# Transformer layer with RG-LRU branch, three-group attention, gating and per-layer embedding

A Trainium2 kernel in raw Bass, and a series of changes to it. Each change is traced through the code, then its result is given.

The sync queue loads weight pieces into the four slots of `raw`, and the pool queue splits each piece into a high and a low part in `ring`, counting `hi_cut` and `w_ready`; the tensor queue waits in `need(p)` and returns ring slots through `w_used`. A first phase computes the gated recurrence over ten channel blocks and spills its result to `y_dram`. A second phase runs 72 projection slots of eight matmul blocks each, then the gate slots. Every six blocks one attention step of a software pipeline over 96 tiles is inserted: the vector queue normalises and rotates, the sync queue turns the tile through DRAM, and the tensor, vector and scalar queues do scores, softmax and values. Later phases merge the three groups, mix the branches and add the per-layer embedding; counting semaphores order everything across queues, and `link` waits order dependent vector work.

## The inputs

The reference program's inputs, by name, type and shape:

~~~text
x: float32 [1, 1024, 1024]
p: float32 [1, 1, 1024, 256]
norm_mix: float32 [1, 1024]
w_in: float32 [1, 1024, 9728]
b_in: float32 [1, 9728]
conv_w: float32 [1, 4, 1280]
conv_b: float32 [1, 1280]
w_rg_a: float32 [1, 10, 128, 128]
b_rg_a: float32 [1, 1280]
w_rg_x: float32 [1, 10, 128, 128]
b_rg_x: float32 [1, 1280]
lru_lambda: float32 [1, 1280]
q_norm: float32 [1, 3, 128]
k_norm: float32 [1, 3, 128]
w_o_rnn: float32 [1, 1280, 1024]
w_o_att: float32 [1, 512, 1024]
w_out: float32 [1, 1024, 1024]
norm_ple: float32 [1, 1024]
w_ple_gate: float32 [1, 1024, 1024]
b_ple_gate: float32 [1, 1024]
w_ple: float32 [1, 256, 1024]
~~~

## The kernel

This version passes the check below. Parts that the changes do not touch are left out, as marked.

~~~python
from contextlib import ExitStack
import numpy as np
import concourse.bass as bass
from concourse import mybir
F32 = mybir.dt.float32
F32R = mybir.dt.float32r
ALU = mybir.AluOpType
ACT = mybir.ActivationFunctionType
P = 128
S = 1024
D = 1024
HALF = 512
NT = S // P
KD = D // P
RNN = 1280
NJ = RNN // P
CONV = 4
LRU_C = 8.0
HEADS = 4
GROUPS = 3
PLE = 256
KP = PLE // P
HD = 128
UNITS = GROUPS * HEADS
CHUNK = 4
CHUNKS = UNITS * 3 // CHUNK
SLOTS_Q = CHUNKS * NT
EPS = 1e-6
SCALE = float(HD) ** -0.5
MASKED = -1.0e30
CLASSES = (1, 4, 8)
QUAD = 32
QUADS = P // QUAD
OFF_Z_RNN = RNN
OFF_QKV = 2 * RNN
OFF_Z_ATT = OFF_QKV + GROUPS * 3 * HEADS * HD
OFF_GATES = OFF_Z_ATT + HEADS * HD
RNN_BLOCKS = 2 * KD + 2
PIECES_RNN = NJ * RNN_BLOCKS // 4
PIECES_QKV = CHUNKS * KD
PIECES_TAIL = (HEADS * KD + 2 * KD * KD + KD * HEADS + KD * NJ) // 4 + 2 * KD + 2 * (KD + KP)
RAW = 4
RING = 16
RING_Q = 12
FIRST_QKV = PIECES_RNN
FIRST_TAIL = FIRST_QKV + PIECES_QKV
PIECES = FIRST_TAIL + PIECES_TAIL
PIECES_Z = (2 * KD + HEADS) * KD // 4
FIRST_O = FIRST_TAIL + PIECES_Z
def ring_slot(p):
    if p < FIRST_QKV:
        return p % RING
    if p < FIRST_O:
        return (p - FIRST_QKV) % RING_Q
    return (p - FIRST_O) % RING
def slot_before(p):
    return max((o for o in range(p) if ring_slot(o) == ring_slot(p)), default=None)
Z_MAIN = [(kind, t, h) for kind, t in [("gate", t) for t in range(11)]
          + [("z", 0), ("gate", 11), ("z", 1), ("gate", 12), ("z", 2), ("gate", 13), ("z", 3)]
          + [("gate", t) for t in range(14, 16)] for h in range(2)]
TILES = UNITS * NT
FIRST_ORDER = (0, 2, 1, 3)
LAST_FIRST = 3
def rnn_done(n):
    return FIRST_ORDER.index(n) + 1 if n < 4 else n + 1
START = [("norm", t) for t in range(4)] + [("hn", n) for n in range(6)] + [("norm", 4), ("hn", 6), ("hn", 7)] \
    + [("norm", t) for t in range(5, NT)] + [("hn", n) for n in range(KD, 2 * KD)]
LAG_QK, LAG_ET, LAG_PV = 4, 5, 6
STEPS = TILES + LAG_PV
FIRST_STEP, STEP_BLOCKS = 90, 6
STEP_AT = {FIRST_STEP + STEP_BLOCKS * A: A for A in range(STEPS)}
def main_order():
    order = []
    for K in range(1, KD * (SLOTS_Q + len(Z_MAIN)) + 1):
        if K % KD == 0:
            order.append(("slot", K // KD - 1))
        if K in STEP_AT:
            order.append(("step", STEP_AT[K]))
    return order
MAIN_ORDER = main_order()
def loaded_after(G):
    if G < SLOTS_Q:
        c, s = divmod(G, NT)
        return FIRST_QKV + KD * (c + 1) + (KD // 2 if s < 2 else KD)
    return FIRST_TAIL + max(KD, G - SLOTS_Q + 11)
Q_STAT = 15
P_CUT = (2, 4)
WARM = 16
SOFTPLUS_AT = 12
N_A = 4 * NJ
N_Z = N_A + SLOTS_Q
N_O = N_Z + len(Z_MAIN)
N_W = N_O + 3 * 2 * KD
N_P = N_W + 2 * NT
def o_step(i):
    stage, r = divmod(i, 2 * KD)
    h, d = divmod(r, KD) if stage == 2 else (r % 2, r // 2)
    return stage, d, h
def prev_tile(g, tile):
    lag = (1, HEADS, NT)[g]
    return tile - lag if tile >= lag else None
def has_prev(g, tile):
    return prev_tile(g, tile) is not None
def last_reader(g, tile):
    lag = (1, HEADS, NT)[g]
    return tile + lag if tile + lag < NT else tile
def stat_column(g):
    u, s = divmod(g, NT)
    return u * NT + 2 * (s % 4) + s // 4 if u // HEADS == 1 else g
PERM_FIRST, PERM_FREE = 19, 23
PERM_BLOCKS = [(h, i) for h in range(2) for i in range(2 * KD)]
PERM_PIECE = {FIRST_QKV + 2 * KD + RING_Q: 0, FIRST_QKV + 3 * KD + RING_Q: 1}
def part_of(u, x):
    g, h = divmod(u, HEADS)
    c, b = divmod(3 * h + x, CHUNK)
    return 3 * g + c, b
def parts_in(c):
    g, r = divmod(c, 3)
    return [(HEADS * g + (CHUNK * r + b) // 3, (CHUNK * r + b) % 3, b) for b in range(CHUNK)]
def chunk_sources(c):
    g, r = divmod(c, 3)
    u, col = HEADS * g + CHUNK * r // 3, CHUNK * r % 3 * HD
    width = 3 * HD - col
    return (u, col, width, 0), (u + 1, 0, HALF - width, width)
def raw_count(p):
    loads = [2 if FIRST_QKV <= o < FIRST_TAIL else 1 for o in range(p % RAW, p + 1, RAW)]
    return 16 * sum(loads)
def units_after(c):
    g, r = divmod(c, 3)
    return [HEADS * g + h for h in ((0,), (1, 2), (3,))[r]]
def std_count(u):
    return 3 * (u // HEADS) + (0, 1, 1, 2)[u % HEADS] + 1
def group_rows(stat, w, g, hd):
    first = (w * TILES + (g * HEADS + hd) * NT) * P
    classes = CLASSES[g]
    return bass.AP(stat.tensor, first, [[P // classes, NT], [NT * P // classes, classes], [1, P // classes]])
def class_rows(mw, g, hd):
    first = (g * HEADS + hd) * NT * P
    classes = CLASSES[g]
    return bass.AP(mw.tensor, first, [[P // classes, NT], [NT * P // classes, classes], [1, P // classes]])
def build_layer(nc, a):
    stack = ExitStack()
    with stack:
        def sem(name):
            return stack.enter_context(nc.semaphore(name))
        base = (nc.sbuf_base + 511) // 512 * 512
        def at(name, shape, dt, off):
            return nc.alloc_sbuf_tensor_at(name, shape, dt, offset=base + off)
        H, RW = 0, 69632
        R = RW + RAW * HALF * 4
        E = R + RING_Q * 2 * HALF * 4
        X = R + RING * 2 * HALF * 4
        C = X + 67584
        ident = at("ident", [P, P], F32, C)
        bias_in = at("bias_in", [P, 76], F32, C + 512)
        chan = at("chan", [P, 8, NJ], F32, C + 832)
        gain_mix = at("gain_mix", [P, KD], F32, C + 1152)
        eps_t = at("eps_t", [P, 1], F32, C + 1184)
# ... lines 159 to 161 left out
        half_x = at("half_x", [P, NT], F32, C + 1440)
        c_pos = at("c_pos", [P, NJ], F32, C + 1312)
        c_neg = at("c_neg", [P, NJ], F32, C + 1376)
        sp_t = at("sp_t", [P, 6, NJ], F32, X + 66560)
        tap_bias = at("tap_bias", [P, NJ], F32, X + 66816)
        hn = at("hn", [P, 2 * KD + 1, S], F32R, H)
        ring = at("ring", [P, RING, 2, HALF], F32R, R)
# ... lines 169 to 171 left out
        warm = at("warm", [P, HALF], mybir.dt.bfloat16, X + 57376)
        x_pad = at("x_pad", [P, 2, S + CONV], F32, X)
        xc = at("xc", [P, 2, S], F32, X + 8224)
        rbuf = at("rbuf", [P, S], F32, X + 16416)
        tbuf = at("tbuf", [P, S], F32, X + 20512)
        abuf = at("abuf", [P, S], F32, X + 24608)
        a2buf = at("a2buf", [P, S], F32, X + 28704)
        ibuf = at("ibuf", [P, 2, S], F32, X + 32800)
        sgbuf = at("sgbuf", [P, 2, S], F32, X + 40992)
        y_hi = at("y_hi", [P, S], F32R, X + 49664)
        y_lo = at("y_lo", [P, S], F32R, X + 53760)
        xc_hi = at("xc_hi", [P, S], F32R, X + 57856)
        xc_lo = at("xc_lo", [P, S], F32R, X + 61952)
        qkv = at("qkv", [P, 3, NT, CHUNK, HD], F32, E)
        qkT = at("qkT", [P, 2, S], F32, E + 49152)
        cossin = at("cossin", [P, NT, 3, HD // 2], F32, E + 57344)
        gain_qk = at("gain_qk", [P, 2, 2, HD], F32, E + 63488)
        masks = at("masks", [P, 3 * P], F32, E + 65536)
        qks = at("qks", [P, 2, 2, HD // 2], F32, E + 69120)
        qkr = at("qkr", [P, 2, 2, 2, HD // 2], F32, E + 70144)
        scores = at("scores", [P, 2, 2 * P], F32, E + 72192)
        probsT = at("probsT", [P, 2, 2 * P], F32, E + 74240)
        o_buf = at("o_buf", [P, 2, 2 * P], F32, E + 76288)
        neg_max = at("neg_max", [P, TILES], F32, E + 78336)
        den = at("den", [P, TILES], F32, E + 78720)
        ssq_qk = at("ssq_qk", [P, HEADS, NT, 2], F32, E + 79104)
        std_qk = at("std_qk", [P, HEADS, NT, 2], F32, E + 79360)
        rstd_qk = at("rstd_qk", [P, NT, 2], F32, E + 79616)
        bias_qkv = at("bias_qkv", [P, 2, HALF], F32, E + 79680)
        spare_first = at("spare_first", [P, 4, 2, P], F32, H)
        spare_last = at("spare_last", [P, 4, 2, P], F32, H + 65536)
        g_out = at("g_out", [P, 2, HALF], F32, H + 65536)
        o_in = at("o_in", [P, 2, S], F32, X)
        wt_in = at("wt_in", [P, 2, S], F32, X + 8192)
        att = at("att", [P, S], F32, X + 16384)
        z_buf = at("z_buf", [P, 2, S], F32, X + 20480)
        stats = at("stats", [96, 2, P], F32, X + 28672)
# ... lines 209 to 215 left out
        NA = 5
# ... lines 217 to 221 left out
        m_hi = at("m_hi", [P, KD, S], F32R, H)
        m_lo = at("m_lo", [P, KD, S], F32R, X)
        x2_off = [X + 49152, X + 53248, X + 57344, X + 61440, H + 32768, H + 36864, X + 32768, X + 36864]
        x2 = [at(f"x2_{t}", [P, D], F32, x2_off[t]) for t in range(NT)]
        xg = [at("xg0", [P, D], F32, X + 40960), at("xg1", [P, D], F32, H + 45056)]
        gain_ple = at("gain_ple", [P, D], F32, X + 45056)
        pT = at("pT", [P, KP, S], F32, H + 40960)
        pT_hi = at("pT_hi", [P, KP, S], F32R, H + 49152)
        pT_lo = at("pT_lo", [P, KP, S], F32R, H + 57344)
        bias_ple = at("bias_ple", [P, D], F32, H + 40960)
        fin = [at(f"fin{i}", [P, HALF], F32, (X + 65536, H + 65536, H + 67584)[i]) for i in range(3)]
        bank = [stack.enter_context(nc.psum_tensor(f"bank{i}", [P, HALF], F32)) for i in range(8)]
        def hn_part(w, k, h):
            return hn[:, 1 + 2 * k + w].rearrange("p (q h i) -> p h q i", q=4, h=2)[:, h]
        def perm_part(w, k, h):
            return hn[:, 2 * k + w].rearrange("p (c n i) -> p n c i", c=4, n=2)[:, h]
        def by_tile(t):
            return t.rearrange("p (q i) -> p q i", q=4)
        gains = bank[4][:, 0:2 * HD].rearrange("p (w d) -> p w d", w=2)
        qkn = bank[4][:, 2 * HD:4 * HD].rearrange("p (w a b) -> p w a b", w=2, a=2)
        def start_bank(n):
            return bank[(4, 5, 6, 7, 1, 3)[n % 6]]
        y_dram = nc.dram_tensor("y_dram", (NJ, 2, P, S), F32, kind="Internal").ap()
        o_dram = nc.dram_tensor("o_dram", (UNITS, P, S), F32, kind="Internal").ap()
        gate_dram = nc.dram_tensor("gate_dram", (2 * KD, P, S), F32, kind="Internal").ap()
        turn_dram = nc.dram_tensor("turn_dram", (4, 2 * QUADS, QUAD, QUADS, QUAD), F32, kind="Internal").ap()
        stat_dram = nc.dram_tensor("stat_dram", (2, TILES, P), F32, kind="Internal").ap()
        mw_dram = nc.dram_tensor("mw_dram", (GROUPS, HEADS * NT, P), F32, kind="Internal").ap()
        raw_in = [sem(f"raw_in{i}") for i in range(RAW)]
        hi_cut = sem("hi_cut")
        w_ready = sem("w_ready")
        w_used = sem("w_used")
        consts_in = sem("consts_in")
        chan_in = sem("chan_in")
        x_in = [sem(f"x_in{t}") for t in range(NT)]
        vec_step = sem("vec_step")
        act_step = sem("act_step")
        consts_set = sem("consts_set")
# ... lines 260 to 366 left out
        def token_order(t):
            return t.rearrange("p (i c) -> p c i", c=4)
        def class_order(t):
            return t.rearrange("p (c i) -> p c i", c=4)
        def chunk_bias(c):
            return bass.AP(a["bias_qkv"].tensor, c * HALF, [[0, P], [1, HALF]])
        block = stack.enter_context(nc.Block())
        @block.sync
        def _(sp):
            def load(s, src):
                sp.dma_start(raw[:, s], src).then_inc(raw_in[s], 16)
# ... lines 378 to 401 left out
            def turn_tile(g):
                r, s = g % 2, g % NT
                squares = turn_dram[g % 4]
                sp.wait_ge(qkr_done, g + 1)
                if g >= 4:
                    sp.wait_ge(qkT_in[r], 16 * ((g - 4) // 2 + 1))
                for i in range(QUADS):
                    sp.dma_start(squares[:, :, i].rearrange("b i j -> i b j"),
                                 qkr[i * QUAD:(i + 1) * QUAD, r].rearrange("p w a b -> p (w a b)").rearrange(
                                     "p (b j) -> p b j", j=QUAD)).then_inc(turn_out[r], 16)
                sp.wait_ge(turn_out[r], 16 * QUADS * (g // 2 + 1))
                if g >= NT:
                    old = g - NT
# ... lines 415 to 427 left out
        def _(pool):
            steps = [0]
            def pool_link(ins):
                steps[0] += 1
                ins.then_inc(pool_step, 1)
                pool.wait_ge(pool_step, steps[0])
            def softplus():
                G = nc.gpsimd
                pool.wait_ge(lam_ratio, 1)
                q, z, z2, sr, mx = (sp_t[:, i] for i in (2, 3, 4, 5, 0))
                pool_link(G.tensor_tensor(z2, z, z, ALU.mult))
                pool_link(G.tensor_scalar(sr, z2, 1.0 / 15, 1.0 / 13, ALU.mult, ALU.add))
                for odd in (11, 9, 7, 5, 3, 1):
                    pool_link(G.tensor_tensor(q, sr, z2, ALU.mult))
                    pool_link(G.tensor_scalar(sr, q, 1.0 / odd, None, ALU.add))
                pool_link(G.tensor_tensor(q, sr, z, ALU.mult))
                pool_link(G.tensor_scalar(mx, chan[:, 7], -1.0, 0.0, ALU.mult, ALU.max))
                pool_link(G.tensor_scalar(q, q, 2.0, None, ALU.mult))
                pool_link(G.tensor_tensor(sr, q, mx, ALU.add))
                pool_link(G.tensor_scalar(c_pos[:], sr, LRU_C, None, ALU.mult))
                G.tensor_scalar(c_neg[:], sr, -LRU_C, None, ALU.mult).then_inc(c_done, 1)
            nc.gpsimd.memset(warm[:], 0.0).then_inc(warm_set, 1)
            nc.gpsimd.memset(eps_t[:], EPS).then_inc(consts_set, 1)
            def lo_part(p):
                pool.wait_ge(hi_cut, p + 1)
                nc.gpsimd.tensor_tensor(ring[:, ring_slot(p), 1], raw[:, p % RAW],
                                        ring[:, ring_slot(p), 0].bitcast(F32), ALU.subtract).then_inc(w_ready, 1)
            def hi_part(p):
                nc.gpsimd.tensor_scalar(ring[:, ring_slot(p), 0], raw[:, p % RAW], 1.0, 1.0,
                                        ALU.mult, ALU.mult).then_inc(hi_cut, 1)
            def permute_hn(h):
                if h == 0:
                    pool.wait_ge(proj_done, N_A + PERM_FIRST + 1)
                    pool.wait_ge(qkv_done, NT)
                else:
                    pool.wait_ge(proj_done, N_A + PERM_FREE + 1)
                    pool.wait_ge(sq_done, PERM_FREE)
                for m in range(2 * KD * h, 2 * KD * (h + 1)):
                    i = PERM_BLOCKS[m][1]
                    if i:
                        pool.wait_ge(perm_done, m)
                    dst = hn[:, i].rearrange("p (c n q i) -> p n c q i", c=4, n=2, q=4)[:, h]
                    src = hn[:, 1 + i].bitcast(F32).rearrange("p (q n i c) -> p n c q i", q=4, n=2, c=4)[:, h]
                    nc.gpsimd.tensor_scalar(dst, src, 1.0, 1.0, ALU.mult, ALU.mult).then_inc(perm_done, 1)
            for p in range(PIECES):
                if p >= 1:
                    lo_part(p - 1)
                if p in PERM_PIECE:
                    permute_hn(PERM_PIECE[p])
                pool.wait_ge(raw_in[p % RAW], raw_count(p))
                if slot_before(p) is not None:
                    pool.wait_ge(w_used, slot_before(p) + 1)
                if p == FIRST_O:
                    pool.wait_ge(pv_done, TILES)
                if p == SOFTPLUS_AT:
                    softplus()
                hi_part(p)
            lo_part(PIECES - 1)
        @block.scalar
        def _(act):
            steps = [0]
            def act_link(ins):
                steps[0] += 1
                ins.then_inc(act_step, 1)
                act.wait_ge(act_step, steps[0])
            act.wait_ge(consts_set, 1)
            act_link(nc.scalar.activation(std_x[:, 0:1], eps_t[:], ACT.Sqrt))
            for what, i in START:
                if what == "norm":
                    act.wait_ge(x_in[i], 16)
                    act_link(nc.scalar.activation(x_junk[:], x_nat[:, i], ACT.Square, accum_out=ssq_x[:, i:i + 1]))
                    nc.scalar.activation(std_x[:, i:i + 1], ssq_x[:, i:i + 1], ACT.Sqrt, bias=eps_t[:],
                                         scale=1.0 / D).then_inc(x_std, 1)
# ... lines 501 to 514 left out
            def spill_y(j):
                act.wait_ge(y_cut, j + 1)
                act.dma_start(y_dram[j, 0], y_hi[:].bitcast(F32)).then_inc(y_out, 16)
                act.dma_start(y_dram[j, 1], y_lo[:].bitcast(F32)).then_inc(y_out, 16)
            for j in range(NJ + 1):
                if j >= 1:
                    i = j - 1
                    if i >= 2:
                        act.wait_ge(y_done, i - 1)
                    for h in range(2):
                        act.wait_ge(proj_done, rnn_done(4 * i + 2 + h))
                        nc.scalar.activation(sgbuf[:, i % 2, h * HALF:(h + 1) * HALF], bank[2 + h][:], ACT.Sigmoid,
                                             bias=bias_in[:, NJ + i:NJ + i + 1]).then_inc(z_sig, 1)
                if j < NJ:
                    if j >= 2:
# ... lines 530 to 539 left out
                if j >= 1:
# ... lines 541 to 547 left out
                    for h in range(2):
# ... lines 549 to 551 left out
                        nc.scalar.activation(ibuf[:, i % 2, hs], bank[6 + h][:], ACT.Sigmoid,
                                             bias=chan[:, 6, i:i + 1]).then_inc(rg_read, 1)
                    act.wait_ge(r_done, 2 * i + 2)
                    nc.scalar.activation(tbuf[:], rbuf[:], ACT.Tanh, scale=c_pos[:, i:i + 1])
# ... lines 556 to 561 left out
            spill_y(NJ - 1)
            act.wait_ge(y_done, NJ)
            act.dma_start(bias_qkv[:, 1], chunk_bias(1)).then_inc(bq_in[1], 16)
            def load_gains(g, n):
                act.dma_start(gain_qk[:, g % 2:g % 2 + n].rearrange("p g t d -> p (g t d)"),
                              a["gain_qk"][:, g * 2 * HD:(g + n) * 2 * HD].to_broadcast([P, n * 2 * HD])
                              ).then_inc(gq_in, 16)
# ... lines 569 to 571 left out
            def load_cossin(g, half):
                ts = slice(half * NT // 2, (half + 1) * NT // 2)
                old = slice(half, NT, 2) if g == 1 else ts
                act.dma_start(cossin[:, ts, 0:2], a["cossin"][g][:, old]).then_inc(cs_in[half], 16)
            def negate_sin(g, half):
                ts = slice(half * NT // 2, (half + 1) * NT // 2)
                act.wait_ge(cs_in[half], 16 * (g + 1))
                nc.scalar.activation(cossin[:, ts, 2], cossin[:, ts, 1], ACT.Copy, scale=-1.0).then_inc(cs_neg[half], 1)
            for half in range(2):
                load_cossin(0, half)
            def squares(T):
# ... lines 583 to 592 left out
                if s == NT - 1:
                    act.wait_ge(sq_done, T + 1)
                    units = units_after(c)
                    if units[-1] >= HEADS:
                        act.wait_ge(qkr_done, (units[-1] - HEADS) * NT + 1)
                    hs = slice(units[0] % HEADS, units[-1] % HEADS + 1)
                    nc.scalar.activation(std_qk[:, hs].rearrange("p u a b -> p (u a b)"),
                                         ssq_qk[:, hs].rearrange("p u a b -> p (u a b)"), ACT.Sqrt,
                                         bias=eps_t[:], scale=1.0 / HD).then_inc(std_done, 1)
                    if c + 2 < CHUNKS:
                        act.dma_start(bias_qkv[:, c % 2], chunk_bias(c + 2)
                                      ).then_inc(bq_in[c % 2], 16)
            def attention(A):
                if A == 0:
                    for half in range(2):
                        negate_sin(0, half)
                for half in range(2):
                    g, r = divmod(A - 1 + (NT // 2) * (1 - half), HEADS * NT)
                    if r == 0 and 1 <= g < GROUPS:
                        act.wait_ge(qkr_done, A - 1)
                        load_cossin(g, half)
                        if g == 2 and half == 0:
                            load_gains(2, 1)
                    if r == 1 and 1 <= g < GROUPS:
                        negate_sin(g, half)
                g = A - LAG_QK
                if 0 <= g < TILES:
                    grp, tile = g // (HEADS * NT), g % NT
                    c0 = 0 if has_prev(grp, tile) else P
                    col = stat_column(g)
                    act.wait_ge(max_done, g + 1)
                    nc.scalar.activation(scores[:, g % 2, c0:], scores[:, g % 2, c0:], ACT.Exp, scale=-1.0,
                                         bias=neg_max[:, col:col + 1], accum_out=den[:, col:col + 1]
                                         ).then_inc(exp_done, 1)
                g = A - LAG_ET
                if 0 <= g < TILES:
                    grp, tile = g // (HEADS * NT), g % NT
                    c0 = 0 if has_prev(grp, tile) else P
                    act.wait_ge(et_done, g + 1)
                    if g >= 2:
                        act.wait_ge(pv_done, g - 1)
                    nc.scalar.activation(probsT[:, g % 2, c0:], bank[6][:, c0:2 * P], ACT.Copy).then_inc(etc_done, 1)
                g = A - LAG_PV
                if 0 <= g < TILES:
                    pair, b = divmod(g, 2)
                    act.wait_ge(pv_done, g + 1)
                    if pair >= 2 and b == 0:
                        act.wait_ge(o_out[pair % 2], 16 * (pair // 2))
                    nc.scalar.activation(o_buf[:, pair % 2, b * P:(b + 1) * P], bank[7][:, 0:P],
                                         ACT.Copy).then_inc(ot_done, 1)
                    if b:
                        act.wait_ge(ot_done, g + 1)
                        u, s = divmod(g - 1, NT)
                        dst = o_dram[u, :, s * P:(s + 2) * P].rearrange("p (b q) -> p b q", b=2)
                        if u // HEADS == 1:
                            n, c = divmod(s, 4)
                            dst = o_dram[u].rearrange("p (c n q) -> p c n q", c=4, n=2)[:, c:c + 2, n]
                        act.dma_start(dst, o_buf[:, pair % 2].rearrange("p (b q) -> p b q", b=2)
                                      ).then_inc(o_out[pair % 2], 16)
            for what, G in MAIN_ORDER:
# ... lines 653 to 681 left out
                if q == Q_STAT + 5:
                    act.wait_ge(mw_out, 16 * (1 + 2 * HEADS))
                    for r in range(2):
                        act.wait_ge(o_out[r], 16 * TILES // 4)
                loads = range(0)
                if q == Q_STAT + 5:
# ... lines 688 to 806 left out
        def _(dve):
            steps = [0]
            def link(ins):
                steps[0] += 1
                ins.then_inc(vec_step, 1)
                dve.wait_ge(vec_step, steps[0])
            V = nc.vector
# ... lines 814 to 829 left out
            link(V.tensor_tensor(tap_bias[:], bias_in[:, 0:NJ], chan[:, CONV - 1], ALU.mult))
            V.tensor_tensor(tap_bias[:], tap_bias[:], chan[:, 4], ALU.add).then_inc(tap_set, 1)
            dve.wait_ge(lam_exp, 1)
            link(V.tensor_scalar(sp_t[:, 2], sp_t[:, 1], 2.0, None, ALU.add))
            link(V.reciprocal(sp_t[:, 4], sp_t[:, 2]))
            V.tensor_tensor(sp_t[:, 3], sp_t[:, 1], sp_t[:, 4], ALU.mult).then_inc(lam_ratio, 1)
            def take_qkv(T):
# ... lines 837 to 843 left out
                V.tensor_tensor(qkv[:, c % 3, s], by_tile(bank[(N_A + T) % 4][:]),
                                by_tile(bias_qkv[:, c % 2]) if c else spare_first[:, :, 0],
                                ALU.add).then_inc(qkv_done, 1)
            for j in range(NJ + 1):
                if j >= 1:
                    i = j - 1
                    for h in range(2):
                        dve.wait_ge(z_sig, 2 * i + 1 + h)
                        hs = slice(h * HALF, (h + 1) * HALF)
                        V.scalar_tensor_tensor(sgbuf[:, i % 2, hs], bank[2 + h][:], bias_in[:, NJ + i:NJ + i + 1],
                                               sgbuf[:, i % 2, hs], ALU.add, ALU.mult).then_inc(sz_done, 1)
                if j < NJ:
                    b = j % 2
                    for h in range(2):
                        hs = slice(h * HALF, (h + 1) * HALF)
                        def shifted(k):
                            return x_pad[:, b, k + h * HALF:k + (h + 1) * HALF]
# ... lines 861 to 874 left out
                if j >= 1:
                    i = j - 1
                    b = i % 2
                    dve.wait_ge(rg_read, 2 * i + 2)
                    link(V.tensor_tensor(ibuf[:, b], ibuf[:, b], xc[:, b], ALU.mult))
                    dve.wait_ge(a2_done, i + 1)
                    V.scalar_tensor_tensor(tbuf[:], a2buf[:], 1.0, tbuf[:], ALU.add, ALU.mult).then_inc(g_done, 1)
                    if j == NJ:
                        take_qkv(0)
# ... lines 884 to 897 left out
                    V.tensor_tensor(y_lo[:], ibuf[:, b], y_hi[:].bitcast(F32), ALU.subtract).then_inc(y_cut, 1)
            dve.wait_ge(y_cut, NJ)
            def merge_step(i):
                hd, g = divmod(i, GROUPS)
# ... lines 902 to 909 left out
                else:
                    link(V.tensor_tensor(o, o, w, ALU.mult))
                    if g == 1:
                        o4 = o.rearrange("p (c n i) -> p c n i", c=4, n=2)
                        a4 = att[:].rearrange("p (n i c) -> p c n i", c=4, n=2)
                        for n in range(2):
                            ins = V.tensor_tensor(a4[:, :, n], a4[:, :, n], o4[:, :, n], ALU.add)
                    else:
                        o4 = o.rearrange("p (c i) -> p c i", c=8)
                        a4 = att[:].rearrange("p (i c) -> p c i", c=8)
                        ins = V.tensor_tensor(a4, a4, o4, ALU.add)
                    ins.then_inc(ow_used, 1)
                    dve.wait_ge(ow_used, i + 1)
            def attention(A):
                g = A - LAG_QK
                if 0 <= g < TILES:
                    grp, tile = g // (HEADS * NT), g % NT
                    c0 = 0 if has_prev(grp, tile) else P
                    dve.wait_ge(qk_done, g + 1)
                    if g >= 2:
                        dve.wait_ge(et_done, g - 1)
                    V.tensor_tensor_reduce(out=scores[:, g % 2, c0:], in0=bank[5][:, c0:2 * P],
                                           in1=masks[:, c0:2 * P] if grp < 2 else masks[:, 2 * P:],
                                           scale=-SCALE,
                                           scalar=3.0e38, op0=ALU.add, op1=ALU.min,
                                           accum_out=neg_max[:, stat_column(g):stat_column(g) + 1]
                                           ).then_inc(max_done, 1)
                g = A
                if g < TILES:
                    u, s = divmod(g, NT)
                    grp = u // HEADS
                    if g == 0:
                        dve.wait_ge(acon_in, 32)
                        dve.wait_ge(y_out, 32 * NJ)
                    if s == 0:
                        dve.wait_ge(std_done, std_count(u))
                        link(V.reciprocal(rstd_qk[:].rearrange("p a b -> p (a b)"),
                                          std_qk[:, u % HEADS].rearrange("p a b -> p (a b)")))
                    if u % HEADS == 0 and s % (NT // 2) == 0:
                        dve.wait_ge(cs_neg[s // (NT // 2)], grp + 1)
                    if u % HEADS == 0 and s == 0:
                        dve.wait_ge(gq_in, 16 if grp < 2 else 32)
                        if g == 0:
                            dve.wait_ge(rg_read, 2 * NJ)
                        link(V.tensor_copy(gains, gain_qk[:, grp % 2]))
                    for w in range(2):
                        c, b = part_of(u, w)
                        ins = V.scalar_tensor_tensor(qkn[:, w].rearrange("p a b -> p (a b)"),
                                                     qkv[:, c % 3, s, b], rstd_qk[:, s, w:w + 1],
                                                     gains[:, w], ALU.mult, ALU.mult)
                    link(ins)
                    if g >= 1:
                        dve.wait_ge(qkr_done, g)
                    cs4 = cossin[:, s, 0].unsqueeze(1).unsqueeze(1).to_broadcast([P, 2, 2, HD // 2])
                    sn4 = cossin[:, s, 1:3].unsqueeze(1).to_broadcast([P, 2, 2, HD // 2])
                    V.tensor_tensor(qks[:, :, ::-1], qkn, sn4, ALU.mult)
                    link(V.tensor_tensor(qkn, qkn, cs4, ALU.mult))
                    link(V.tensor_tensor(qks[:], qkn, qks[:], ALU.add))
                    if g >= 2:
                        dve.wait_ge(turn_out[g % 2], 16 * QUADS * (g // 2))
                    V.transpose(qkr[:, g % 2].rearrange("p w a b -> p (w a b)"),
                                qks[:].rearrange("p w a b -> p (w a b)")).then_inc(qkr_done, 1)
            for what, G in MAIN_ORDER:
                if what == "step":
                    attention(G)
                    continue
                if G < SLOTS_Q:
                    if G >= 3:
                        take_qkv(G)
                    continue
                q = G - SLOTS_Q
                if q == Q_STAT:
                    dve.wait_ge(statT_done, 2)
                    V.tensor_copy(stats[:].rearrange("p a b -> p (a b)"), bank[4][0:96, 0:2 * P]).then_inc(stat_set, 1)
                if q == Q_STAT + 2:
                    dve.wait_ge(rows_in, 16 * 2 * (1 + 2 * HEADS))
                    view = [rows[:, 0, :, :]] + [rows[:, g, :, :].rearrange("p w (c i) -> p w i c", c=CLASSES[g])
                                                 for g in (1, 2)]
                    def nat(t, g):
                        return t if g == 0 else t.rearrange("p (i c) -> p i c", c=CLASSES[g])
                    neg = [v[:, 0] for v in view]
                    dn = [v[:, 1] for v in view]
                    link(V.tensor_copy(merge_m[:], neg[0]))
                    for g in (1, 2):
                        link(V.tensor_tensor(nat(merge_m[:], g), nat(merge_m[:], g), neg[g], ALU.min))
                    for g in range(GROUPS):
                        ins = V.tensor_tensor(nat(merge_d[:, g], g), nat(merge_m[:], g), neg[g], ALU.subtract)
                    ins.then_inc(mdiff_done, 1)
                    dve.wait_ge(mexp_done, 1)
                    for g in range(GROUPS):
                        link(V.tensor_tensor(nat(merge_d[:, g], g), nat(merge_w[:, g], g), dn[g], ALU.mult))
                    link(V.tensor_tensor(merge_s[:], merge_d[:, 0], merge_d[:, 1], ALU.add))
                    link(V.tensor_tensor(merge_s[:], merge_s[:], merge_d[:, 2], ALU.add))
                    link(V.reciprocal(merge_m[:], merge_s[:]))
                    for g in range(GROUPS):
                        out = merge_d[:, g].rearrange("p (c i) -> p i c", c=CLASSES[g]) if g else merge_d[:, 0]
                        ins = V.tensor_tensor(out, nat(merge_w[:, g], g), nat(merge_m[:], g), ALU.mult)
                    ins.then_inc(mw_done, 1)
                if Z_MAIN[q][0] == "z":
# ... lines 1009 to 1015 left out
                    V.scalar_tensor_tensor(z_buf[:, t % 2, hs], bank[n % 4][:],
                                           bias_in[:, OFF_Z_ATT // P + t:OFF_Z_ATT // P + t + 1],
                                           z_buf[:, t % 2, hs], ALU.add, ALU.mult).then_inc(za_done, 1)
                    if h == 1:
                        dve.wait_ge(za_done, 2 * t + 2)
# ... lines 1021 to 1029 left out
            for i in range(3 * n_stage):
# ... lines 1031 to 1038 left out
                else:
                    V.tensor_tensor(gt, bank[n % 4][:], gt, ALU.mult).then_inc(o_evac, 1)
                    dve.wait_ge(o_evac, i + 1)
                    if stage == 1:
                        V.tensor_tensor(msum[:, d, hs], msum[:, d, hs], gt, ALU.add).then_inc(m_sum, 1)
                    else:
                        V.tensor_tensor(gt, msum[:, d, hs], gt, ALU.add).then_inc(vec_sum, 1)
                        dve.wait_ge(m_hi_done, i - 2 * n_stage + 1)
                        V.tensor_tensor(m_lo[:, d, hs], gt, m_hi[:, d, hs].bitcast(F32),
# ... lines 1048 to 1055 left out
            for i in range(2 * NT):
# ... lines 1057 to 1061 left out
                hs = slice(eh * HALF, (eh + 1) * HALF)
                V.tensor_tensor(x2[t][:, hs], bank[n % 4][:], x2[t][:, hs], ALU.add).then_inc(x2_done, 1)
                if i in P_CUT:
                    k = P_CUT.index(i)
# ... lines 1066 to 1079 left out
            for i in range(2 * NT + 1):
                if i < 2 * NT:
# ... lines 1082 to 1085 left out
                    if i >= 3:
                        dve.wait_ge(fin_out[i % 3], 16 * (i // 3))
                    V.tensor_tensor(fin[i % 3][:], bank[n % 4][:], bias_ple[:, hs], ALU.add).then_inc(pre_done, 1)
                if i < 2:
                    xgT_lo(NT - 2 + i)
                if i >= 1:
# ... lines 1092 to 1098 left out
                    dve.wait_ge(pe_mul, m + 1)
                    V.tensor_tensor(fin[m % 3][:], fin[m % 3][:], x2[t][:, hs], ALU.add).then_inc(fin_done, 1)
        @block.tensor
        def _(pe):
            T = nc.tensor
            seen = [0]
            def need(p):
                if p + 1 > seen[0]:
                    pe.wait_ge(w_ready, p + 1)
                    seen[0] = p + 1
# ... lines 1109 to 1116 left out
            def part(p, cs=slice(0, HALF)):
                return ring[:, ring_slot(p), 0, cs], ring[:, ring_slot(p), 1, cs]
# ... lines 1119 to 1134 left out
            def hn_half(h):
                return lambda k: (hn_part(0, k, h), hn_part(1, k, h))
            def perm_half(h):
                return lambda k: (perm_part(0, k, h), perm_part(1, k, h))
# ... lines 1139 to 1154 left out
                def moving(k):
                    for m in within.get((n, k), ()):
                        input_transposes(m)
                    pe.wait_ge(hn_lo_done, h * KD + max(k + 1, 4 * h))
                    return hn_half(h)(k)
                return moving
            pe.wait_ge(warm_set, 1)
            def keep_busy(n):
                for _ in range(n):
                    T.matmul(bank[2][:], warm[:, 0:P], warm[:], start=True, stop=True)
# ... lines 1165 to 1171 left out
            def gate_products(j):
                if j == 0:
                    pe.wait_ge(hn_lo_done, 2 * KD)
                else:
                    pe.wait_ge(rg_read, 2 * j)
                for h in range(2):
                    pe.wait_ge(xc_cut, 2 * j + h + 1)
# ... lines 1179 to 1188 left out
            def bank_free(n):
                if n >= 4:
                    pe.wait_ge(*evacuated(n - 4))
# ... lines 1192 to 1201 left out
            def attention(A):
                g = A - LAG_QK
                if 0 <= g < TILES:
                    grp, tile = g // (HEADS * NT), g % NT
                    prev = has_prev(grp, tile)
                    if g == 0:
                        pe.wait_ge(rg_read, 2 * NJ)
                    pe.wait_ge(qkT_in[g % 2], 16 * (g // 2 + 1))
                    if g >= 1:
                        pe.wait_ge(max_done, g)
                    keys = qkT[:, 1, (prev_tile(grp, tile) if prev and grp == 0 else tile) * P:(tile + 1) * P]
                    if prev and grp == 1:
                        keys = qkT[:, 1].rearrange("p (n c q) -> p c n q", n=2, c=4)[:, tile % 4]
                    T.matmul(bank[5][:, 0 if prev else P:2 * P], qkT[:, 0, tile * P:(tile + 1) * P],
                             keys, start=True, stop=True).then_inc(qk_done, 1)
                g = A - LAG_ET
                if 0 <= g < TILES:
                    grp, tile = g // (HEADS * NT), g % NT
                    pe.wait_ge(exp_done, g + 1)
                    if g >= 1:
                        pe.wait_ge(etc_done, g)
                    for b in ((0, 1) if has_prev(grp, tile) else (1,)):
                        ins = T.transpose(bank[6][:, b * P:(b + 1) * P], scores[:, g % 2, b * P:(b + 1) * P], ident[:])
                    ins.then_inc(et_done, 1)
                g = A - LAG_PV
                if 0 <= g < TILES:
                    grp, tile = g // (HEADS * NT), g % NT
                    c, vb = part_of(g // NT, 2)
                    pe.wait_ge(etc_done, g + 1)
                    if g >= 1:
                        pe.wait_ge(ot_done, g)
                    parts = (0, 1) if has_prev(grp, tile) else (1,)
                    for b in parts:
                        ins = T.matmul(bank[7][:, 0:P], qkv[:, c % 3, tile if b else prev_tile(grp, tile), vb],
                                       probsT[:, g % 2, b * P:(b + 1) * P], start=b == parts[0], stop=b == 1)
                    ins.then_inc(pv_done, 1)
            def positions(grp, tile, w):
                h, q = divmod(tile, 4)
                if grp == 0:
                    return lambda k: hn_part(w, k, h)[:, q]
                if grp == 1:
                    return lambda k: perm_part(w, k, h)[:, q]
                return lambda k: hn[:, 2 * k + w, 2 * q * P:2 * (q + 1) * P].rearrange("p (i u) -> p u i", u=2)[:, h]
            for G in range(SLOTS_Q):
# ... lines 1246 to 1249 left out
                for k in range(KD):
                    p = FIRST_QKV + KD * c + k
                    need(p)
                    if c == 3 and s in (0, 4):
                        pe.wait_ge(perm_done, 2 * KD * (s // 4) + 2 * (k + 1))
                    ins = passes(bank[n % 4][:], (hi(k), lo(k)), part(p), k == 0, k == KD - 1)
                    if k == KD - 1:
                        ins.then_inc(proj_done, 1)
                        used[0] = int(s == NT - 1)
                    elif s == NT - 1:
                        ins.then_inc(w_used, 1)
                    if KD * G + k + 1 in STEP_AT:
                        attention(STEP_AT[KD * G + k + 1])
            def step_after(q):
                def after_block(b):
                    if KD * (SLOTS_Q + q) + b + 1 in STEP_AT:
                        attention(STEP_AT[KD * (SLOTS_Q + q) + b + 1])
                return after_block
            for q, (kind, t, h) in enumerate(Z_MAIN):
                n = N_Z + q
                bank_free(n)
                transposed(n, 4 * FIRST_TAIL + (q // 2) * KD, KD, perm_half(h), h == 1, step_after(q))
                if q == Q_STAT:
                    pe.wait_ge(max_done, TILES)
                    pe.wait_ge(exp_done, TILES)
                    pe.wait_ge(qkr_done, TILES)
                    for w, st in enumerate((neg_max, den)):
                        T.transpose(bank[4][0:TILES, w * P:(w + 1) * P], st[:], ident[:]).then_inc(statT_done, 1)
            first = 4 * FIRST_TAIL + (len(Z_MAIN) // 2) * KD
            for stage, blocks in enumerate((HEADS, NA, NA)):
                if stage == 0:
                    pe.wait_ge(ya_done, HEADS)
                elif stage == 1:
                    pe.wait_ge(yra_in, 16 * 2 * NA)
                else:
                    pe.wait_ge(yrb_in, 16 * 2 * 3)
                    pe.wait_ge(yrc_in, 16 * 2)
                for i in range(stage * 2 * KD, (stage + 1) * 2 * KD):
                    _, d, h = o_step(i)
                    hs = slice(h * HALF, (h + 1) * HALF)
                    bank_free(N_O + i)
                    def moving(b):
                        if stage == 0:
                            return ya_hi[:, b, hs], ya_lo[:, b, hs]
# ... lines 1294 to 1344 left out
def blocks(w, col):
    return [w[k * P:(k + 1) * P, col:col + P] for k in range(w.shape[0] // P)]
def in_pieces(parts):
    b = np.stack(parts)
    return np.ascontiguousarray(b.reshape(-1, 4, P, P).transpose(0, 2, 1, 3).reshape(-1, P, 4 * P))
def columns(v):
    return np.ascontiguousarray(v.reshape(-1, P).T)
# ... lines 1352 to 1370 left out
def kernel(**inputs):
# ... lines 1372 to 1418 left out
    aps = {k[3:]: nc.dram_tensor(k, v.shape, mybir.dt.from_np(v.dtype), kind="ExternalInput").ap()
           for k, v in arrays.items()}
    aps["out"] = nc.dram_tensor("out", (S, D), F32, kind="ExternalOutput").ap()
# ... lines 1422 to 1425 left out
~~~

## The check

Each version is built for the chip and then run in the instruction-level simulator with its race detector on. The run must end, and the outputs must be finite and agree with the reference within bounds. A version can fail by a data race (a PSUM bank conflict among them), a semaphore race, a deadlock, NaN or inf, wrong values, a read of memory that it has not written, or a refusal by the build. The simulator fills memory that was never written with NaN and refuses most reads of bytes that still belong to an earlier tile.

## Change 1, to the kernel above

~~~diff
--- before.py
+++ after.py
@@ -81,7 +81,7 @@
 def loaded_after(G):
     if G < SLOTS_Q:
         c, s = divmod(G, NT)
-        return FIRST_QKV + KD * (c + 1) + (KD // 2 if s < 2 else KD)
+        return FIRST_QKV + KD * (c + 1) + (0 if s < 1 else KD // 2 if s < 3 else KD)
     return FIRST_TAIL + max(KD, G - SLOTS_Q + 11)
 Q_STAT = 15
 P_CUT = (2, 4)
@@ -187,6 +187,7 @@
         cossin = at("cossin", [P, NT, 3, HD // 2], F32, E + 57344)
         gain_qk = at("gain_qk", [P, 2, 2, HD], F32, E + 63488)
         masks = at("masks", [P, 3 * P], F32, E + 65536)
+        qkn = at("qkn", [P, 2, 2, HD // 2], F32, E + 68096)
         qks = at("qks", [P, 2, 2, HD // 2], F32, E + 69120)
         qkr = at("qkr", [P, 2, 2, 2, HD // 2], F32, E + 70144)
         scores = at("scores", [P, 2, 2 * P], F32, E + 72192)
@@ -1272,7 +1273,6 @@
                 if q == Q_STAT:
                     pe.wait_ge(max_done, TILES)
                     pe.wait_ge(exp_done, TILES)
-                    pe.wait_ge(qkr_done, TILES)
                     for w, st in enumerate((neg_max, den)):
                         T.transpose(bank[4][0:TILES, w * P:(w + 1) * P], st[:], ident[:]).then_inc(statT_done, 1)
             first = 4 * FIRST_TAIL + (len(Z_MAIN) // 2) * KD
~~~

The change shifts the `loaded_after` thresholds, declares an SBUF `qkn`, and drops the `qkr_done` wait before the statistics transposes. Two things are to be checked: whether every vector access to `gains` and `qkn` in `bank[4]` is ordered before those transposes by `max_done` and `exp_done`, and whether each piece is loaded without `need(p)` and the sync queue's waits blocking each other.

The later line that sets `qkn` from `bank[4]` rebinds the name, so `attention` still writes PSUM and leaves the SBUF `qkn` untouched. In the vector queue's `attention(95)` the last access to the bank is `link(V.tensor_tensor(qks[:], qkn, qks[:], ALU.add))`, which waits on `vec_step` for its completion; `V.transpose` reads only `qks`. The reduce that raises `max_done` to 96 is issued in `attention(99)`, behind that wait. `max_done` at `TILES` therefore covers every vector access to `gains` and `qkn`, and `exp_done` covers the last `den`.

The new bound for chunk c is 45 + 8(c + 1) at its slot 0, four more at slots 1 and 2, eight more from slot 3. It never falls, and it admits all of chunk c + 1 five slots before `need(p)` asks for it. Pieces 4 to 7 of that chunk reuse the `raw` slots of pieces 0 to 3, whose `lo_part` calls at the loop top precede the next piece's `w_used` wait. Pieces 0 to 3 take ring slots last used in slot 8c - 1; pieces 4 to 7 take slots last used in slot 8c + 7, before slot 8c + 9 admits more. No load depends on a slot that needs it.

Verdict: it passes the check.

Result: the version passed the check.

## Change 2, to the kernel above

~~~diff
--- before.py
+++ after.py
@@ -1272,7 +1272,6 @@
                 if q == Q_STAT:
                     pe.wait_ge(max_done, TILES)
                     pe.wait_ge(exp_done, TILES)
-                    pe.wait_ge(qkr_done, TILES)
                     for w, st in enumerate((neg_max, den)):
                         T.transpose(bank[4][0:TILES, w * P:(w + 1) * P], st[:], ident[:]).then_inc(statT_done, 1)
             first = 4 * FIRST_TAIL + (len(Z_MAIN) // 2) * KD
~~~

The change removes the tensor queue's wait for `qkr_done` at `TILES` before `neg_max` and `den` are transposed into `bank[4]`. Two things are to be checked: whether `max_done` at `TILES` implies, through `turn_out`, `qkT_in` and `qk_done`, that the last `qkr_done` has risen, and whether every vector access to `gains` and `qkn` precedes the first transpose's write.

For tile 95 the tensor queue waits for `qkT_in[1]` at 16 * 48 = 768 before the matmul that raises `qk_done` to 96. The vector reduce waits for that 96 before it raises `max_done` to 96. `turn_tile(95)` begins with `sp.wait_ge(qkr_done, g + 1)`, which is 96, ahead of its four `turn_out` copies. At 16 per odd tile, 768 includes tile 95, so `max_done` at `TILES` implies that `qkr_done` stands at 96.

`gains` is read by the two `scalar_tensor_tensor` instructions of a tile. `qkn` is last read by `link(V.tensor_tensor(qks[:], qkn, qks[:], ALU.add))`, and `link` waits for that instruction's completion. `V.transpose` reads `qks`, which is SBUF. This ends in `attention(95)`, while the reduce that makes `max_done` 96 is issued in `attention(99)` on the same queue, behind the wait. The vector queue next touches `bank[4]` in the copy into `stats`, after `statT_done` reaches 2. The remaining waits cover the whole bank before the first transpose writes it.

Verdict: it passes the check.

Result: the version passed the check.

## Change 3, on top of change 1

~~~diff
--- before.py
+++ after.py
@@ -238,8 +238,6 @@
             return hn[:, 2 * k + w].rearrange("p (c n i) -> p n c i", c=4, n=2)[:, h]
         def by_tile(t):
             return t.rearrange("p (q i) -> p q i", q=4)
-        gains = bank[4][:, 0:2 * HD].rearrange("p (w d) -> p w d", w=2)
-        qkn = bank[4][:, 2 * HD:4 * HD].rearrange("p (w a b) -> p w a b", w=2, a=2)
         def start_bank(n):
             return bank[(4, 5, 6, 7, 1, 3)[n % 6]]
         y_dram = nc.dram_tensor("y_dram", (NJ, 2, P, S), F32, kind="Internal").ap()
@@ -471,8 +469,6 @@
                     src = hn[:, 1 + i].bitcast(F32).rearrange("p (q n i c) -> p n c q i", q=4, n=2, c=4)[:, h]
                     nc.gpsimd.tensor_scalar(dst, src, 1.0, 1.0, ALU.mult, ALU.mult).then_inc(perm_done, 1)
             for p in range(PIECES):
-                if p >= 1:
-                    lo_part(p - 1)
                 if p in PERM_PIECE:
                     permute_hn(PERM_PIECE[p])
                 pool.wait_ge(raw_in[p % RAW], raw_count(p))
@@ -480,6 +476,8 @@
                     pool.wait_ge(w_used, slot_before(p) + 1)
                 if p == FIRST_O:
                     pool.wait_ge(pv_done, TILES)
+                if p >= 1:
+                    lo_part(p - 1)
                 if p == SOFTPLUS_AT:
                     softplus()
                 hi_part(p)
@@ -948,28 +946,23 @@
                                           std_qk[:, u % HEADS].rearrange("p a b -> p (a b)")))
                     if u % HEADS == 0 and s % (NT // 2) == 0:
                         dve.wait_ge(cs_neg[s // (NT // 2)], grp + 1)
-                    if u % HEADS == 0 and s == 0:
                         dve.wait_ge(gq_in, 16 if grp < 2 else 32)
-                        if g == 0:
-                            dve.wait_ge(rg_read, 2 * NJ)
-                        link(V.tensor_copy(gains, gain_qk[:, grp % 2]))
                     for w in range(2):
                         c, b = part_of(u, w)
                         ins = V.scalar_tensor_tensor(qkn[:, w].rearrange("p a b -> p (a b)"),
                                                      qkv[:, c % 3, s, b], rstd_qk[:, s, w:w + 1],
-                                                     gains[:, w], ALU.mult, ALU.mult)
+                                                     gain_qk[:, grp % 2, w], ALU.mult, ALU.mult)
                     link(ins)
-                    if g >= 1:
-                        dve.wait_ge(qkr_done, g)
+                    if g >= 2:
+                        dve.wait_ge(turn_out[g % 2], 16 * QUADS * (g // 2))
+                    rot = qkr[:, g % 2]
                     cs4 = cossin[:, s, 0].unsqueeze(1).unsqueeze(1).to_broadcast([P, 2, 2, HD // 2])
                     sn4 = cossin[:, s, 1:3].unsqueeze(1).to_broadcast([P, 2, 2, HD // 2])
-                    V.tensor_tensor(qks[:, :, ::-1], qkn, sn4, ALU.mult)
-                    link(V.tensor_tensor(qkn, qkn, cs4, ALU.mult))
-                    link(V.tensor_tensor(qks[:], qkn, qks[:], ALU.add))
-                    if g >= 2:
-                        dve.wait_ge(turn_out[g % 2], 16 * QUADS * (g // 2))
-                    V.transpose(qkr[:, g % 2].rearrange("p w a b -> p (w a b)"),
-                                qks[:].rearrange("p w a b -> p (w a b)")).then_inc(qkr_done, 1)
+                    V.tensor_tensor(rot, qkn[:], cs4, ALU.mult)
+                    link(V.tensor_tensor(qks[:, :, ::-1], qkn[:], sn4, ALU.mult))
+                    link(V.tensor_tensor(qkn[:], rot, qks[:], ALU.add))
+                    V.transpose(rot.rearrange("p w a b -> p (w a b)"), qkn[:].rearrange("p w a b -> p (w a b)")
+                                ).then_inc(qkr_done, 1)
             for what, G in MAIN_ORDER:
                 if what == "step":
                     attention(G)
~~~

The change moves `lo_part(p - 1)` behind the waits for piece p, and rewrites the rotation to use the SBUF `qkn`, `qkr` and `gain_qk` directly. Two things are to be checked: whether piece p's load never depends on work that needs `w_ready` for piece p - 1, and whether `V.transpose` has finished reading `qkn` before the next tile overwrites it.

At p = 65 `lo_part(64)` now stands behind the `w_used` wait. `slot_before(65)` is 53, the first piece of chunk 1, which the tensor queue releases only in slot 15. Piece 68 shares `raw` slot 0 with piece 64, and `loaded_after(11)` = 69 admits it at slot 11. Slot 15 lies behind `attention(5)` at block 120, which needs tile 1 from that same sync queue. So piece 68's load does depend on work held up with `lo_part(64)`.

The vector queue meets another fault sooner, at step 1, block 96. Tile 0 ends with `V.transpose` reading `qkn` and raising `qkr_done`. In tile 1, s = 1 skips the `std_done`, `cs_neg` and `gq_in` waits, the `turn_out` wait needs g >= 2, and `dve.wait_ge(qkr_done, g)` is deleted. The last `vec_step` count belongs to the add before the transpose. The Trainium skill, page "VectorE: DVE Perf Modes", says the drain is no data-visibility fence. Tile 1's `scalar_tensor_tensor` thus writes `qkn` unordered against the transpose's read, a data race.

Verdict: it fails with a data race.

Result: the version failed with a data race.

~~~text
RaceCondition: Single-core race (core 0)
WRITE(qkn_85) without proper synchronization with prior op READ(qkn_85) which is DVE instruction #257, but this WRITE is only synchronized with DVE instructions through #256.
Prior Instruction I-5439 : DVE StreamTranspose wait:S[vec_step]>=109 out=[dt.float32@qkr_87_set:[[512, 128], [1, 256]]] in=[dt.float32@qkn_85_set:[[256, 128], [1, 256]]]  update:S[qkr_done]++1
[cut]
~~~

## Change 4, to the kernel above

~~~diff
--- before.py
+++ after.py
@@ -81,7 +81,7 @@
 def loaded_after(G):
     if G < SLOTS_Q:
         c, s = divmod(G, NT)
-        return FIRST_QKV + KD * (c + 1) + (KD // 2 if s < 2 else KD)
+        return FIRST_QKV + KD * (c + 1) + (0 if s < 1 else KD // 2 if s < 3 else KD)
     return FIRST_TAIL + max(KD, G - SLOTS_Q + 11)
 Q_STAT = 15
 P_CUT = (2, 4)
~~~

The change alters `loaded_after` so that a chunk's first slot allows no pieces of the next chunk, and its next two slots allow half. Two things are to be checked: whether every piece is loaded before `need(p)` requires it without a cycle through the sync queue's waits, and whether the pool's `w_used` and `permute_hn` waits can all be met under the new load order.

With c, s = divmod(G, 8) the new bound is 45 + 8(c + 1) at s = 0, four more at s = 1 and 2, and eight more from s = 3. It never falls and always covers chunk c. It covers chunk c + 1 from slot 8c + 3, while `need(p)` first asks for that chunk in slot 8c + 8. Pieces 4 to 7 of chunk c + 1 reuse the `raw` slots of pieces 0 to 3, whose `lo_part` calls at the loop top need no `w_used` of the later piece. Loading them waits on no later slot.

In this range `slot_before(p)` settles at p - 12. Pieces 0 to 3 of chunk c + 1 follow pieces last used in slot 8c - 1; pieces 4 to 7 follow pieces last used in slot 8c + 7. `permute_hn(0)` at piece 73 needs `proj_done` 60, slot 19, and slot 24 first uses its result. `permute_hn(1)` at piece 81 follows piece 80, admitted at slot 25, needs `proj_done` 64, slot 23, and slot 28 first uses it. Every wait points to an earlier slot.

Verdict: it passes the check.

Result: the version passed the check.

## Change 5, on top of change 4

~~~diff
--- before.py
+++ after.py
@@ -187,6 +187,7 @@
         cossin = at("cossin", [P, NT, 3, HD // 2], F32, E + 57344)
         gain_qk = at("gain_qk", [P, 2, 2, HD], F32, E + 63488)
         masks = at("masks", [P, 3 * P], F32, E + 65536)
+        qkn = at("qkn", [P, 2, 2, HD // 2], F32, E + 68096)
         qks = at("qks", [P, 2, 2, HD // 2], F32, E + 69120)
         qkr = at("qkr", [P, 2, 2, 2, HD // 2], F32, E + 70144)
         scores = at("scores", [P, 2, 2 * P], F32, E + 72192)
@@ -237,8 +238,6 @@
             return hn[:, 2 * k + w].rearrange("p (c n i) -> p n c i", c=4, n=2)[:, h]
         def by_tile(t):
             return t.rearrange("p (q i) -> p q i", q=4)
-        gains = bank[4][:, 0:2 * HD].rearrange("p (w d) -> p w d", w=2)
-        qkn = bank[4][:, 2 * HD:4 * HD].rearrange("p (w a b) -> p w a b", w=2, a=2)
         def start_bank(n):
             return bank[(4, 5, 6, 7, 1, 3)[n % 6]]
         y_dram = nc.dram_tensor("y_dram", (NJ, 2, P, S), F32, kind="Internal").ap()
@@ -470,10 +469,10 @@
                     src = hn[:, 1 + i].bitcast(F32).rearrange("p (q n i c) -> p n c q i", q=4, n=2, c=4)[:, h]
                     nc.gpsimd.tensor_scalar(dst, src, 1.0, 1.0, ALU.mult, ALU.mult).then_inc(perm_done, 1)
             for p in range(PIECES):
+                if p in PERM_PIECE:
+                    permute_hn(PERM_PIECE[p])
                 if p >= 1:
                     lo_part(p - 1)
-                if p in PERM_PIECE:
-                    permute_hn(PERM_PIECE[p])
                 pool.wait_ge(raw_in[p % RAW], raw_count(p))
                 if slot_before(p) is not None:
                     pool.wait_ge(w_used, slot_before(p) + 1)
@@ -947,28 +946,25 @@
                                           std_qk[:, u % HEADS].rearrange("p a b -> p (a b)")))
                     if u % HEADS == 0 and s % (NT // 2) == 0:
                         dve.wait_ge(cs_neg[s // (NT // 2)], grp + 1)
-                    if u % HEADS == 0 and s == 0:
                         dve.wait_ge(gq_in, 16 if grp < 2 else 32)
-                        if g == 0:
-                            dve.wait_ge(rg_read, 2 * NJ)
-                        link(V.tensor_copy(gains, gain_qk[:, grp % 2]))
+                    if g >= 1:
+                        dve.wait_ge(qkr_done, g)
                     for w in range(2):
                         c, b = part_of(u, w)
                         ins = V.scalar_tensor_tensor(qkn[:, w].rearrange("p a b -> p (a b)"),
                                                      qkv[:, c % 3, s, b], rstd_qk[:, s, w:w + 1],
-                                                     gains[:, w], ALU.mult, ALU.mult)
+                                                     gain_qk[:, grp % 2, w], ALU.mult, ALU.mult)
                     link(ins)
-                    if g >= 1:
-                        dve.wait_ge(qkr_done, g)
+                    if g >= 2:
+                        dve.wait_ge(turn_out[g % 2], 16 * QUADS * (g // 2))
+                    rot = qkr[:, g % 2]
                     cs4 = cossin[:, s, 0].unsqueeze(1).unsqueeze(1).to_broadcast([P, 2, 2, HD // 2])
                     sn4 = cossin[:, s, 1:3].unsqueeze(1).to_broadcast([P, 2, 2, HD // 2])
-                    V.tensor_tensor(qks[:, :, ::-1], qkn, sn4, ALU.mult)
-                    link(V.tensor_tensor(qkn, qkn, cs4, ALU.mult))
-                    link(V.tensor_tensor(qks[:], qkn, qks[:], ALU.add))
-                    if g >= 2:
-                        dve.wait_ge(turn_out[g % 2], 16 * QUADS * (g // 2))
-                    V.transpose(qkr[:, g % 2].rearrange("p w a b -> p (w a b)"),
-                                qks[:].rearrange("p w a b -> p (w a b)")).then_inc(qkr_done, 1)
+                    V.tensor_tensor(rot, qkn[:], cs4, ALU.mult)
+                    link(V.tensor_tensor(qks[:, :, ::-1], qkn[:], sn4, ALU.mult))
+                    link(V.tensor_tensor(qkn[:], rot, qks[:], ALU.add))
+                    V.transpose(rot.rearrange("p w a b -> p (w a b)"), qkn[:].rearrange("p w a b -> p (w a b)")
+                                ).then_inc(qkr_done, 1)
             for what, G in MAIN_ORDER:
                 if what == "step":
                     attention(G)
~~~

The change puts `permute_hn` before `lo_part(p - 1)`, moves `qkn` to SBUF, drops `gains`, and rewrites the rotation around `qkr`. Two things are to be checked: whether the `proj_done` and `sq_done` counts that `permute_hn` awaits are reachable without `w_ready` for piece p - 1, and whether the bytes of `qkn` hold no other live data when `attention` writes them.

`permute_hn(0)` at p = 73 waits for `proj_done` 60, slot 19; `permute_hn(1)` at p = 81 waits for `proj_done` 64, slot 23, and `sq_done` 23. The slots up to 23 belong to chunks 0 to 2, whose last piece is 68, so `need(p)` asks for `w_ready` 69 at most. The delayed calls are `lo_part(72)` and `lo_part(80)`. Their `raw` slots go to pieces 76 and 84, admitted from slots 19 and 27. Through slot 19 the tensor queue runs steps up to 11, needing tile 7, whose step lies at block 132, before slot 19 ends at 160. No circle forms.

`qkn` takes 1024 bytes from E + 68096, between the end of `masks` at E + 67072 and `qks` at E + 69120. That is X + 51712, inside `y_hi`. The `spill_y` copies add 32 to `y_out` for each of ten blocks, and `dve.wait_ge(y_out, 32 * NJ)` at tile 0 awaits all 320. Between tiles, `dve.wait_ge(qkr_done, g)` now precedes both `scalar_tensor_tensor` writes, so the previous transpose has finished reading `qkn`.

Verdict: it passes the check.

Result: the version passed the check.
